# A change to a kernel

A Trainium2 kernel in Tile. Each change is traced through the code before it is run; then its result is given, and at the end why.

## The inputs

From the reference program:

~~~python
D_MODEL = 1024
BATCH = 1
SEQ = 1024
DEPTH = 1
MIX_WIDTH = D_MODEL
FOX_WIDTH = MIX_WIDTH // 2
FOX_HEAD_DIM = 64
FOX_HEADS = FOX_WIDTH // FOX_HEAD_DIM
GLA_WIDTH = MIX_WIDTH - FOX_WIDTH
GLA_HEADS = 4
GLA_VAL_DIM = GLA_WIDTH // GLA_HEADS
GLA_KEY_DIM = GLA_VAL_DIM // 2
GLA_KEY_WIDTH = GLA_HEADS * GLA_KEY_DIM
GLA_GATE_RANK = 16
GLA_GATE_TEMP = 16.0
GLA_CHUNK = 64
Q_BLOCK = 128
D_FF = ((8 * D_MODEL // 3 + 255) // 256) * 256
LN_EPS = 1e-5
RMS_EPS = 1e-6
N_MOD = 6
DEEPNORM_ALPHA = (2.0 * DEPTH) ** 0.25
DEEPNORM_BETA = (8.0 * DEPTH) ** -0.25
IN_SPLITS = [
    FOX_WIDTH,
    FOX_WIDTH,
    FOX_WIDTH,
    FOX_HEADS,
    GLA_KEY_WIDTH,
    GLA_KEY_WIDTH,
    GLA_WIDTH,
    GLA_GATE_RANK,
    GLA_WIDTH,
]
IN_WIDTH = sum(IN_SPLITS)
kernel_name = "hymba_fox_gla_deepnorm_adaln_layer"
_drawn_inputs = setup_inputs
def setup_inputs(seed: int = 0) -> dict:
    key = jax.random.key(seed)
    ks = jax.random.split(key, 17)
    f32 = jnp.float32
    nrm = lambda k, shape, s: (jax.random.normal(k, shape, f32) * s)
    return {
        "x": nrm(ks[0], (BATCH, SEQ, D_MODEL), 1.0),
        "c": nrm(ks[1], (BATCH, D_MODEL), 1.0),
        "w_c": nrm(ks[2], (D_MODEL, N_MOD * D_MODEL), 0.3 * D_MODEL ** -0.5),
        "b_c": nrm(ks[3], (N_MOD * D_MODEL,), 0.02),
        "w_in": nrm(ks[4], (D_MODEL, IN_WIDTH), D_MODEL ** -0.5),
        "b_f": nrm(ks[5], (FOX_HEADS,), 0.1),
        "w_a2": nrm(ks[6], (GLA_GATE_RANK, GLA_KEY_WIDTH), GLA_GATE_RANK ** -0.5),
        "b_a": nrm(ks[7], (GLA_KEY_WIDTH,), 0.1),
        "g_gla": 1.0 + nrm(ks[8], (GLA_WIDTH,), 0.02),
        "w_o": nrm(ks[9], (MIX_WIDTH, D_MODEL), DEEPNORM_BETA * MIX_WIDTH ** -0.5),
        "ln1_g": 1.0 + nrm(ks[10], (D_MODEL,), 0.02),
        "ln1_b": nrm(ks[11], (D_MODEL,), 0.02),
        "w_gate": nrm(ks[12], (D_MODEL, D_FF), D_MODEL ** -0.5),
        "w_up": nrm(ks[13], (D_MODEL, D_FF), D_MODEL ** -0.5),
        "w_down": nrm(ks[14], (D_FF, D_MODEL), DEEPNORM_BETA * D_FF ** -0.5),
        "ln2_g": 1.0 + nrm(ks[15], (D_MODEL,), 0.02),
        "ln2_b": nrm(ks[16], (D_MODEL,), 0.02),
    }
def setup_inputs(seed=0):
    import zlib
    import numpy as np
    out = dict(_drawn_inputs(seed))
    spreads = {}
    factors = {'b_f': 27.486,
     'b_a': 4.432,
     'g_gla': 21.652,
     'ln1_g': 2.77,
     'ln1_b': 2.673,
     'ln2_g': 23.059,
     'ln2_b': 23.18}
    for name, (base, spread) in spreads.items():
        noise = np.random.default_rng([zlib.crc32(name.encode()), seed]).standard_normal(out[name].shape)
        drawn = base * np.exp(spread * noise) if base else spread * noise
        out[name] = jnp.asarray(drawn.astype(out[name].dtype))
    for name, factor in factors.items():
        out[name] = (out[name] * factor).astype(out[name].dtype)
    return out
~~~

## The kernel

This version passes the check below. Parts that the changes do not touch are left out, as marked.

~~~python
from contextlib import ExitStack
import concourse.bass as bass
import concourse.tile as tile
from concourse import bass_utils, mybir
from concourse.masks import make_identity
from concourse._compat import with_exitstack
F32 = mybir.dt.float32
F32R = mybir.dt.float32r
U8 = mybir.dt.uint8
I32 = mybir.dt.int32
AF = mybir.ActivationFunctionType
ALU = mybir.AluOpType
P = 128
D = 1024
S = 1024
NK = D // P
NT = S // P
FOX_H = 8
GLA_H = 4
GATE_TEMP = 16.0
D_FF = 2816
NF = D_FF // P
LN_EPS = 1e-5
RMS_EPS = 1e-6
ALPHA = 2.0 ** 0.25
C_FQ, C_FK, C_FV, C_FF = 0, 512, 1024, 1536
C_GQ, C_GK, C_GV, C_GA, C_GR = 1544, 1800, 2056, 2568, 2584
# ... lines 28 to 51 left out
):
    nc = tc.nc
    xr = x[0]
    outr = out[0]
    cp = ctx.enter_context(tc.tile_pool(name="consts", bufs=1))
    wp = ctx.enter_context(tc.tile_pool(name="weights", bufs=3))
    sp = ctx.enter_context(tc.tile_pool(name="slots", bufs=1))
    mp = ctx.enter_context(tc.tile_pool(name="small", bufs=2))
    pp = ctx.enter_context(tc.tile_pool(name="psum", bufs=1, space=bass.MemoryType.PSUM))
    dp = ctx.enter_context(tc.tile_pool(name="scratch", bufs=1, space=bass.MemoryType.DRAM))
    uid = [0]
    def nm(s):
        uid[0] += 1
        return f"{s}_{uid[0]}"
    def slot(i, shape=(1024,), dt=F32, name="t"):
        return sp.tile([P, *shape], dt, tag=f"s{i}", name=nm(name))
    def bank(tag, name="ps"):
        return pp.tile([P, 512], F32, tag=tag, name=nm(name))
    def wide(tag, name="pw"):
        return pp.tile([P, 1024], F32, tag=tag, name=nm(name))
    def wtile(kind, shape, dt):
        return wp.tile([P, *shape], dt, tag=kind, name=nm(kind))
    def split(dst_hi, dst_lo, src):
        nc.scalar.copy(dst_hi, src)
        nc.vector.tensor_tensor(dst_lo, src, dst_hi.bitcast(F32), op=ALU.subtract)
    def load_split(shape, src):
        raw = wtile("raw", shape, F32)
        nc.sync.dma_start(raw, src)
        hi = wtile("hi", shape, F32R)
        lo = wtile("lo", shape, F32R)
        split(hi, lo, raw)
        return hi, lo
    def mm3(ps, lh, ll, rh, rl, start, stop):
        nc.tensor.matmul(ps, lh, rh, start=start, stop=False)
        nc.tensor.matmul(ps, lh, rl, start=False, stop=False)
        nc.tensor.matmul(ps, ll, rh, start=False, stop=stop)
    def dump(name, ap):
        if dbg is not None and name in dbg:
            nc.sync.dma_start(dbg[name], ap)
    ident = cp.tile([P, P], F32, name="ident")
    make_identity(nc, ident)
    ones = cp.tile([P, P], F32, name="ones")
    nc.vector.memset(ones, 1.0)
    half_neg = cp.tile([P, 4], F32, name="half_neg")
    nc.vector.memset(half_neg, -0.5)
    vrows = cp.tile([64, P], F32, name="vrows")
    nc.vector.memset(vrows, 0.0)
    nc.sync.dma_start(vrows[48:56, :], c.rearrange("o (k p) -> (o k) p", p=P))
    nc.sync.dma_start(vrows[0:48, :], b_c.rearrange("(m p) -> m p", p=P))
    nc.sync.dma_start(vrows[56:58, :], b_a.rearrange("(m p) -> m p", p=P))
    vps = wide("w1", "vps")
    nc.tensor.transpose(vps[:, 0:64], vrows, ident[0:64, 0:64])
    cols = cp.tile([P, 64], F32, name="cols")
    nc.vector.tensor_copy(cols, vps[:, 0:64])
    mcol = cp.tile([P, 4, 8], F32, name="mcol")
    cmask_f = mp.tile([P, P], F32, tag="mh", name="cmask_f", bufs=1)
    nc.gpsimd.affine_select(
        cmask_f, ones, pattern=[[1, P]], compare_op=ALU.is_ge, fill=0.0, base=0, channel_multiplier=-1
    )
    cmask = cp.tile([P, P], U8, name="cmask")
    nc.vector.tensor_copy(cmask, cmask_f)
    wc_v = w_c.rearrange("(k p) (m n) -> p k m n", p=P, n=D)
    uh, ul = [], []
    sacc = [bank(f"b{i}", "sacc") for i in range(4)]
    w0 = wide("w0", "sacc")
    sacc += [w0[:, 0:512], w0[:, 512:1024]]
    for j in range(NK):
        js = slice(j * P, (j + 1) * P)
        wc = []
        for g in range(2):
# ... lines 122 to 127 left out
        wh, wl = load_split((384,), w_in[js, C_GQ : C_GQ + 384])
        acc = mp.tile([P, 2 * P], F32, tag="m1", name=nm("macc"))
# ... lines 130 to 147 left out
        uf = slot(29 + j % 2, name="uf")
# ... lines 149 to 151 left out
        hi = slot(2 * j, dt=F32R, name="uh")
# ... lines 153 to 161 left out
    gq = [slot(16, name="gq"), slot(17, name="gq")]
    gk = [slot(18, name="gk"), slot(19, name="gk")]
    for m in range(3):
        dst = [gq[0], gq[1], gk[0]][m]
        for h in range(2):
            hs = slice(h * 512, (h + 1) * 512)
            if m < 2:
                nc.scalar.mul(dst[:, hs], sacc[2 * m + h], 0.125)
            else:
                nc.scalar.copy(dst[:, hs], sacc[2 * m + h])
    if stop == "mod":
        for i in range(8):
            dump(f"uh{i}", uh[i].bitcast(F32)); dump(f"ul{i}", ul[i].bitcast(F32))
        dump("gq0", gq[0]); dump("gq1", gq[1]); dump("gk0", gk[0])
        return
    pb = [0]
    def pbank(n=4, first=0):
        pb[0] += 1
        return bank(f"b{first + pb[0] % n}", "acc")
    def proj_feat(col, dst, scale, nb):
        wv = w_in[:, col : col + P].rearrange("(k p) n -> p k n", p=P)
        wh, wl = load_split((NK, P), wv)
        for h in range(2):
            hs = slice(h * 512, (h + 1) * 512)
            ps = pbank(nb)
            for k in range(NK):
                mm3(ps, wh[:, k, :], wl[:, k, :], uh[k][:, hs], ul[k][:, hs], k == 0, k == NK - 1)
            if scale == 1.0:
                nc.scalar.copy(dst[:, hs], ps)
            else:
                nc.scalar.mul(dst[:, hs], ps, scale)
    def proj_tok(col, n, nb, evac):
        ws = []
        for g in range(2):
            wv = w_in[g * 512 : (g + 1) * 512, col : col + n].rearrange("(k p) n -> p k n", p=P)
            ws.append(load_split((4, n), wv))
        for t in range(NT):
            ts = slice(t * P, (t + 1) * P)
            ps = pbank(nb)
            for k in range(NK):
                wh, wl = ws[k // 4]
                nc.tensor.matmul(ps[:, 0:n], uh[k][:, ts], wh[:, k % 4, :], start=k == 0, stop=False)
                nc.tensor.matmul(ps[:, 0:n], uh[k][:, ts], wl[:, k % 4, :], start=False, stop=False)
                nc.tensor.matmul(ps[:, 0:n], ul[k][:, ts], wh[:, k % 4, :], start=False, stop=k == NK - 1)
            evac(t, ps)
    grow_d = dp.tile([2, D], F32, name="grow_d")
    def mod_rest(m):
        acc = slot(28 + (m - 2), name="wacc")
        for k in range(NK):
            raw = wtile("raw", (D,), F32)
            nc.sync.dma_start(raw, w_c[k * P : (k + 1) * P, m * D : (m + 1) * D])
            if k == 0:
                nc.vector.tensor_scalar(acc, raw, cols[:, 48:49], None, op0=ALU.mult)
            else:
                nc.vector.scalar_tensor_tensor(
                    acc, raw, cols[:, 48 + k : 49 + k], acc, op0=ALU.mult, op1=ALU.add
                )
        ps = wide("w1", "mps")
        if m in (3, 4):
            for j in range(NK):
                nc.tensor.matmul(ps[:, j : j + 1], acc[:, j * P : (j + 1) * P], ones[:, 0:1], start=True, stop=True)
            bias = cols[:, 8 * m : 8 * m + 8]
            if m == 3:
                nc.vector.tensor_tensor(mcol[:, 2, :], ps[:, 0:8], bias, op=ALU.add)
            else:
                nc.vector.scalar_tensor_tensor(mcol[:, 3, :], ps[:, 0:8], 1.0, bias, op0=ALU.add, op1=ALU.add)
        else:
            row = slot(32, name="grow")
            brow = slot(33, name="brow")
            nc.sync.dma_start(brow[0:1, :], b_c[m * D : (m + 1) * D].rearrange("(o n) -> o n", o=1))
            for h in range(2):
                hs = slice(h * 512, (h + 1) * 512)
                nc.tensor.matmul(ps[0:1, hs], ones[:, 0:1], acc[:, hs], start=True, stop=True)
            nc.vector.scalar_tensor_tensor(row[0:1, :], ps[0:1, :], 1.0, brow[0:1, :], op0=ALU.add, op1=ALU.add)
            i = 0 if m == 2 else 1
            nc.sync.dma_start(grow_d[i : i + 1, :], row[0:1, :])
    proj_feat(C_GK + 128, gk[1], 1.0, 4)
    gv = [slot(20 + i, (2, 512), name="gv") for i in range(4)]
    ga_tok = cp.tile([P, NT, 16], F32, name="ga_tok")
    def gv_t(t):
        return gv[t // 2][:, t % 2, :]
    def evac_gv0(t, ps):
        nc.scalar.copy(gv_t(t)[:, 0:264], ps[:, 0:264])
    def evac_gv1(t, ps):
        nc.scalar.copy(gv_t(t)[:, 264:512], ps[:, 0:248])
        nc.scalar.copy(ga_tok[:, t, :], ps[:, 248:264])
# ... lines 248 to 254 left out
    def gr_t(t):
        return gr[t // 2][:, t % 2, :]
    def evac_gr(h):
        def f(t, ps):
            nc.scalar.activation(gr_t(t)[:, h * 256 : (h + 1) * 256], ps[:, 0:256], AF.Silu)
            if h == 1:
                nc.gpsimd.tensor_tensor(gr_t(t), gr_t(t), ggb, op=ALU.mult)
        return f
# ... lines 263 to 265 left out
    mod_rest(5)
    def log_sigmoid(ps, bias, t0, t1, t2, n=P):
        nc.vector.tensor_scalar(t0[0:n], ps[0:n], bias, 0.0, op0=ALU.add, op1=ALU.min)
        nc.scalar.activation(t1[0:n], ps[0:n], AF.Abs, bias=bias, scale=1.0)
        nc.scalar.activation(t1[0:n], t1[0:n], AF.Exp, scale=-1.0)
        nc.vector.tensor_scalar(t2[0:n], t1[0:n], 1.0, None, op0=ALU.add)
        nc.vector.scalar_tensor_tensor(t1[0:n], t2[0:n], 1.0, t1[0:n], op0=ALU.subtract, op1=ALU.subtract)
        nc.scalar.activation(t2[0:n], t2[0:n], AF.Ln)
        nc.vector.tensor_tensor(t0[0:n], t0[0:n], t2[0:n], op=ALU.subtract)
        nc.vector.tensor_tensor(t0[0:n], t0[0:n], t1[0:n], op=ALU.add)
    wa2 = cp.tile([16, 256], F32, name="wa2")
    nc.sync.dma_start(wa2, w_a2)
    rmask = cp.tile([P, S], F32, tag="c4b", name="rmask")
    nc.gpsimd.memset(rmask, 1.0)
    nc.gpsimd.memset(rmask.rearrange("p (n t) -> p n t", t=64)[:, :, 0:1], 0.0)
    gbuf = cp.tile([P, 1024], F32, tag="c4a", name="gbuf")
# ... lines 282 to 284 left out
    ssq = cp.tile([P, 2, NT, 2], F32, name="ssq")
    rms = cp.tile([P, 2, NT, 2], F32, name="rms")
    dec = cp.tile([P, 2, 16], F32, name="dec")
    dec12 = cp.tile([P, 2, 8], F32, name="dec12")
# ... lines 289 to 292 left out
    nc.scalar.copy(gaT[0:16, :], gps[0:16, :])
    def ch(t, i):
        return t.rearrange("p (n c t) -> p n c t", c=2, t=64)[:, :, i, :]
    gtmp = []
    for p in range(2):
        t0, t1, t2 = [slot(28 + (0, 3)[p] + i, name="gt") for i in range(3)] if p == 0 else [
            slot(31, name="gt"), slot(32, name="gt"), None]
        gtmp.append([t0, t1, t2])
    def gla_prep(p):
        aps = wide("w0", "aps")
        for h in range(2):
            hs = slice(h * 512, (h + 1) * 512)
            nc.tensor.matmul(aps[:, hs], wa2[:, p * P : (p + 1) * P], gaT[0:16, hs], start=True, stop=True)
        t0, t1, t2 = gtmp[p]
        if t2 is None:
            t2 = slot(33, name="gt")
            gtmp[p][2] = t2
        log_sigmoid(aps, cols[:, 56 + p : 57 + p], t0, t1, t2)
        nc.vector.tensor_tensor_scan(t1, rmask, t0, 0.0, op0=ALU.mult, op1=ALU.add)
        bl = t1.rearrange("p (n t) -> p n t", t=64)[:, :, 63:64]
        nc.scalar.activation(t0, t1, AF.Exp, scale=1.0 / GATE_TEMP)
        nc.vector.tensor_tensor(gq[p], gq[p], t0, op=ALU.mult)
        nc.scalar.activation(t2, t1, AF.Exp, scale=-1.0 / GATE_TEMP)
        nc.vector.tensor_tensor(t2, gk[p], t2, op=ALU.mult)
        nc.scalar.activation(dec[:, p, :], bl.rearrange("p n t -> p (n t)"), AF.Exp, scale=1.0 / GATE_TEMP)
        nc.vector.tensor_tensor(
            t0.rearrange("p (n t) -> p n t", t=64),
            bl.broadcast_to([P, 16, 64]),
            t1.rearrange("p (n t) -> p n t", t=64),
            op=ALU.subtract,
        )
        nc.scalar.activation(t0, t0, AF.Exp, scale=1.0 / GATE_TEMP)
        nc.vector.tensor_tensor(gk[p], gk[p], t0, op=ALU.mult)
        d2 = dec[:, p, :].rearrange("p (n c) -> p n c", c=2)
        nc.vector.tensor_tensor(dec12[:, p, :], d2[:, :, 0], d2[:, :, 1], op=ALU.mult)
        nc.vector.tensor_copy(ch(t1, 0), ch(gk[p], 0))
        nc.vector.tensor_copy(ch(t1, 1), ch(t2, 1))
        nc.vector.tensor_tensor(
            ch(gk[p], 0), ch(gk[p], 0), d2[:, :, 1:2].broadcast_to([P, 8, 64]), op=ALU.mult
        )
        nc.vector.tensor_copy(ch(t0, 0), ch(gq[p], 0))
        nc.vector.tensor_tensor(
            ch(t0, 1), ch(gq[p], 1), d2[:, :, 0:1].broadcast_to([P, 8, 64]), op=ALU.mult
        )
    def gla_pair(p, n):
        q2, k3, ki = gtmp[p]
        ns = slice(n * P, (n + 1) * P)
        at = wide("w0", "at")
        for h in range(2):
            r = slice(64 * h, 64 * h + 64)
            for half, kk in ((0, ki), (1, k3)):
                nc.tensor.matmul(
                    at[:, 512 * h + 64 * half : 512 * h + 64 * half + 64],
                    kk[r, ns],
                    gq[p][r, n * P + 64 * half : n * P + 64 * half + 64],
                    start=True,
                    stop=True,
                )
            nc.vector.copy_predicated(am[n % 2][h], cmask, at[:, 512 * h : 512 * h + P])
        o = bank("b2", "o")
        if n > 0:
            nc.tensor.matmul(o[:, 0:256], q2[:, ns], st[p], start=True, stop=False)
        for h in range(2):
            vs = gv_t(n)[:, (2 * p + h) * P : (2 * p + h + 1) * P]
            nc.tensor.matmul(o[:, h * P : (h + 1) * P], am[n % 2][h], vs, start=(n == 0), stop=(n == 0 or h == 1))
        if n < NT - 1:
            kt = wide("w1", "kt")
            nc.tensor.transpose(kt[:, 0:P], gk[p][:, ns], ident)
            kts = mp.tile([P, P], F32, tag="kts", name=nm("kts"))
            nc.scalar.copy(kts, kt[:, 0:P])
            kv = bank("b3", "kv")
            nc.tensor.matmul(kv[:, 0:256], kts, gv_t(n)[:, 2 * p * P : (2 * p + 2) * P], start=True, stop=True)
            for h in range(2):
                r = slice(64 * h, 64 * h + 64)
                cs = slice(h * P, (h + 1) * P)
                nc.vector.scalar_tensor_tensor(
                    st[p][r, cs], st[p][r, cs], dec12[r, p, n : n + 1], kv[r, cs], op0=ALU.mult, op1=ALU.add
                )
        osb = mp.tile([P, 256], F32, tag="m1", name=nm("osb"))
        nc.scalar.copy(osb, o[:, 0:256])
        sq = mp.tile([P, P], F32, tag="mh", name=nm("sq"), bufs=1)
        for h in range(2):
            nc.scalar.activation(sq, o[:, h * P : (h + 1) * P], AF.Square, accum_out=ssq[:, p, n, h : h + 1])
        nc.vector.tensor_scalar(
            ssq[:, p, n, :], ssq[:, p, n, :], 1.0 / P, RMS_EPS, op0=ALU.mult, op1=ALU.add
        )
        nc.gpsimd.tensor_tensor(rms[:, p, n, :], ssq[:, p, n, :], half_neg[:, 0:2], op=ALU.pow)
        for h in range(2):
            g = gr_t(n)[:, (2 * p + h) * P : (2 * p + h + 1) * P]
            nc.vector.scalar_tensor_tensor(
                g, osb[:, h * P : (h + 1) * P], rms[:, p, n, h : h + 1], g, op0=ALU.mult, op1=ALU.mult
            )
    fqk = {}
    FQ_SLOT = {0: (34, 35), 1: (36, 37), 2: (28, 29), 3: (30, 31)}
    def proj_qk(hp):
        q = slot(FQ_SLOT[hp][0], name="fq")
        k = slot(FQ_SLOT[hp][1], name="fk")
        proj_feat(C_FQ + hp * P, q, 0.125, 2)
        proj_feat(C_FK + hp * P, k, 1.0, 2)
        fqk[hp] = (q, k)
    for p in range(2):
        gla_prep(p)
    for n in range(NT):
        for p in range(2):
            gla_pair(p, n)
    proj_qk(0)
    proj_qk(1)
    proj_qk(2)
    proj_qk(3)
    if stop == "gla":
        for i in range(4):
            dump(f"og{i}", gr[i])
            dump(f"fq{i}", fqk[i][0]); dump(f"fk{i}", fqk[i][1])
        return
    vst = [slot(16 + t, (FOX_H, 2, 64), dt=F32R, name="vst") for t in range(NT)]
    ff_tok = cp.tile([P, NT, 8], F32, name="ff_tok")
    def evac_fv(g):
        def f(t, ps):
            src = ps[:, 0:256].rearrange("p (h d) -> p h d", d=64)
            hi = vst[t][:, 4 * g : 4 * g + 4, 0, :]
            lo = vst[t][:, 4 * g : 4 * g + 4, 1, :]
            nc.scalar.copy(hi, src)
            nc.vector.tensor_tensor(lo, src, hi.bitcast(F32), op=ALU.subtract)
            if g == 1:
                nc.scalar.copy(ff_tok[:, t, :], ps[:, 256:264])
        return f
    proj_tok(C_FV, 256, 2, evac_fv(0))
    proj_tok(C_FV + 256, 264, 2, evac_fv(1))
    bf = cp.tile([8, 1], F32, name="bf")
# ... lines 422 to 425 left out
    f0, f1, f2 = slot(32, name="f0"), slot(33, name="f1"), cp.tile([P, S], F32, tag="c4b", name="f2")
    log_sigmoid(fps, bf, f0, f1, f2, n=8)
# ... lines 428 to 430 left out
    nd = cp.tile([40, S], F32R, tag="c4a", name="nd")
    nc.scalar.copy(nd[0:8], f1[0:8])
    nc.vector.tensor_tensor(nd[32:40], f1[0:8], nd[0:8].bitcast(F32), op=ALU.subtract)
    smask = cp.tile([P, S], F32, tag="c4b", name="smask")
# ... lines 435 to 448 left out
    yp_d = dp.tile([S, D], F32, name="yp_d")
# ... lines 450 to 461 left out
        ts = slice(t * P, (t + 1) * P)
        ps = bank("b3", "yg")
# ... lines 464 to 468 left out
        yt = wtile("raw", (512,), F32)
# ... lines 470 to 472 left out
    for par in range(2):
        a1, a2, b1, b2 = [slot(8 + 4 * par + i, dt=F32R, name="stk") for i in range(4)]
        z = 64 - 64 * par
        nc.gpsimd.memset(a2[z : z + 64].bitcast(F32), 0.0)
        nc.gpsimd.memset(b2[z : z + 64].bitcast(F32), 0.0)
        nc.gpsimd.memset(a2[z : z + 2].bitcast(F32), 1.0)
        nc.gpsimd.memset(b2[z : z + 4].bitcast(F32), -1.0)
        stk.append((a1, a2, b1, b2))
    def fox_stack(h):
        par = h % 2
        fq, fk = fqk[h // 2]
        a1, a2, b1, b2 = stk[par]
        r = slice(64 * par, 64 * par + 64)
        o = slice(64 - 64 * par, 128 - 64 * par)
        z = 64 - 64 * par
        nc.gpsimd.tensor_scalar(a1[r], fq[r], 1.0, 1.0, op0=ALU.mult, op1=ALU.mult)
        nc.gpsimd.tensor_scalar(b1[r], fk[r], 1.0, 1.0, op0=ALU.mult, op1=ALU.mult)
        nc.vector.tensor_tensor(a1[o], fq[r], a1[r].bitcast(F32), op=ALU.subtract)
        nc.vector.tensor_tensor(b2[r], fk[r], b1[r].bitcast(F32), op=ALU.subtract)
        nc.sync.dma_start(a2[r].bitcast(F32), a1[r].bitcast(F32))
        nc.sync.dma_start(b1[o].bitcast(F32), b1[r].bitcast(F32))
        for i in range(2):
            nc.sync.dma_start(a2[z + 2 + i : z + 3 + i].bitcast(F32), nd[32 * i + h : 32 * i + h + 1].bitcast(F32))
            nc.sync.dma_start(b2[z + i : z + i + 1].bitcast(F32), nd[32 * i + h : 32 * i + h + 1].bitcast(F32))
    PSLOT = (32, 33, 34, 35)
    pcount = [0]
    tcount = [0]
    def fox_pair(h, i, of):
        a1, a2, b1, b2 = stk[h % 2]
        n = (2 * i + 2) * P
        ps_ = []
        for j in range(2):
            qb = 2 * i + j
            qs = slice(qb * P, (qb + 1) * P)
            nk = (qb + 1) * P
            sc = wide(f"w{qb % 2}", "sc")
# ... lines 509 to 514 left out
            sm = mp.tile([P, 4], F32, tag="sm", name=nm("sm"), bufs=6)
# ... lines 516 to 551 left out
        tmp = mp.tile([P, 256], F32, tag="m1", name=nm("pvt"))
        nc.scalar.copy(tmp[r, :], pv[o, 0:256])
        nc.vector.tensor_tensor(of[r, i * 256 : (i + 1) * 256], pv[r, 0:256], tmp[r, :], op=ALU.add)
    ofh, ofl = [], []
# ... lines 556 to 558 left out
    for h in range(FOX_H):
        hp = h // 2
# ... lines 561 to 566 left out
        if h % 2 == 1:
            OS = {0: (36, 37), 1: (28, 29), 2: (30, 31), 3: (24, 25)}[hp]
# ... lines 569 to 575 left out
    if stop == "fox":
        for i in range(4):
            dump(f"oh{i}", ofh[i].bitcast(F32)); dump(f"ol{i}", ofl[i].bitcast(F32))
            dump(f"gh{i}", ogh[i].bitcast(F32)); dump(f"gl{i}", ogl[i].bitcast(F32))
        for i in range(8):
            t = slot(8 + i)
            nc.sync.dma_start(t, yp_d[i * P : (i + 1) * P, :])
            dump(f"yg{i}", t)
        return
    tc2 = [0]
    def tmp512(name):
        tc2[0] += 1
        return cp.tile([P, 512], F32, tag=("c4a", "c4b")[tc2[0] % 2], name=nm(name))
    def bcast(i, v, name):
        t = slot(i, name=name)
        nc.sync.dma_start(t, v.partition_broadcast(P))
        return t
    def layer_norm(r, g, b):
        bs = mp.tile([P, 2, 6], F32, tag="bs", name=nm("bs"), bufs=3)
        for h in range(2):
            nc.vector.bn_stats(bs[:, h, :], r[:, h * 512 : (h + 1) * 512])
        mv = mp.tile([P, 4], F32, tag="mv", name=nm("mv"), bufs=3)
        nc.vector.bn_aggr(mv[:, 0:2], bs)
        nc.vector.tensor_scalar(mv[:, 1:2], mv[:, 1:2], LN_EPS, None, op0=ALU.add)
        nc.gpsimd.tensor_tensor(mv[:, 2:3], mv[:, 1:2], half_neg[:, 0:1], op=ALU.pow)
        nc.vector.scalar_tensor_tensor(r, r, mv[:, 0:1], g, op0=ALU.subtract, op1=ALU.mult)
        nc.vector.scalar_tensor_tensor(r, r, mv[:, 2:3], b, op0=ALU.mult, op1=ALU.add)
    gm = bcast(8, grow_d[0, :], "gm")
    l1g = bcast(9, ln1_g, "l1g")
    l1b = bcast(10, ln1_b, "l1b")
    x1_d = dp.tile([S // 2, D], F32, name="x1_d")
    x1s = {}
    def woproj_fox(wf, h, t, r, yp):
        ts = slice(t * P, (t + 1) * P)
        hs = slice(h * 512, (h + 1) * 512)
        ps = bank(f"b{t % 2 + 2}", "yo")
        for k in range(4):
            wh, wl = wf[k // 2]
            nc.tensor.matmul(ps, ofh[k][:, ts], wh[:, k % 2, :], start=k == 0, stop=False)
            nc.tensor.matmul(ps, ofh[k][:, ts], wl[:, k % 2, :], start=False, stop=False)
            nc.tensor.matmul(ps, ofl[k][:, ts], wh[:, k % 2, :], start=False, stop=k == 3)
        nc.vector.tensor_tensor(yp[:, hs], ps, yp[:, hs], op=ALU.add)
        nc.gpsimd.tensor_tensor(yp[:, hs], yp[:, hs], gm[:, hs], op=ALU.mult)
        nc.vector.scalar_tensor_tensor(r[:, hs], r[:, hs], ALPHA, yp[:, hs], op0=ALU.mult, op1=ALU.add)
    def mixer_out(half):
        rt, yt = [], []
        for q in range(4):
            t = 4 * half + q
            r = slot(11 + q + 4 * half, name="r")
            nc.sync.dma_start(r, xr[t * P : (t + 1) * P, :])
            rt.append(r)
            y = slot((0, 1, 2, 3, 4, 5, 6, 7)[q + 4 * half], name="yp")
            nc.sync.dma_start(y, yp_d[t * P : (t + 1) * P, :])
            yt.append(y)
        for h in range(2):
            wf = [
                load_split(
                    (2, 512),
                    w_o[g * 256 : (g + 1) * 256, h * 512 : (h + 1) * 512].rearrange("(k p) n -> p k n", p=P),
                )
                for g in range(2)
            ]
            for q in range(4):
                woproj_fox(wf, h, 4 * half + q, rt[q], yt[q])
        for q in range(4):
            t = 4 * half + q
            layer_norm(rt[q], l1g, l1b)
            if half == 1:
                nc.sync.dma_start(x1_d[q * P : (q + 1) * P, :], rt[q])
        return rt
    U2 = (32, 33, 34, 35, 19, 20, 21, 22)
    def make_u2(half, rt):
        us = []
        for k2 in range(4):
            hi = slot(U2[2 * k2], (2, 512), dt=F32R, name="u2h")
            lo = slot(U2[2 * k2 + 1], (2, 512), dt=F32R, name="u2l")
            for a in range(2):
                k = 2 * k2 + a
                ps = bank(f"b{a}", "u2p")
                for q in range(4):
                    nc.tensor.transpose(ps[:, q * P : (q + 1) * P], rt[q][:, k * P : (k + 1) * P], ident)
                uf = tmp512("uf")
                nc.scalar.activation(
                    uf, ps, AF.Identity, bias=mcol[:, 2, k : k + 1], scale=mcol[:, 3, k : k + 1]
                )
                split(hi[:, a, :], lo[:, a, :], uf)
                us.append((hi[:, a, :], lo[:, a, :]))
        return us
    HT = (0, 1, 2, 3, 4, 5, 6, 7, 23, 24, 25, 26, 27, 28, 29, 30, 31, 36, 37, 8, 9, 10)
    fc = [0]
    def ffn_up(us):
        ht = []
        for f2 in range(NF // 2):
            hh = slot(HT[2 * f2], (2, 512), dt=F32R, name="hh")
            hl = slot(HT[2 * f2 + 1], (2, 512), dt=F32R, name="hl")
            for a in range(2):
                f = 2 * f2 + a
                fs = slice(f * P, (f + 1) * P)
                ps = wide(f"w{fc[0] % 2}", "gu")
                fc[0] += 1
                for m, w in enumerate((w_gate, w_up)):
                    wh, wl = load_split((NK, P), w[:, fs].rearrange("(k p) n -> p k n", p=P))
                    for k in range(NK):
                        mm3(
                            ps[:, m * 512 : (m + 1) * 512], wh[:, k, :], wl[:, k, :], us[k][0], us[k][1],
                            k == 0, k == NK - 1,
                        )
                sg = tmp512("sg")
                nc.scalar.activation(sg, ps[:, 0:512], AF.Silu)
                nc.vector.tensor_tensor(sg, ps[:, 512:1024], sg, op=ALU.mult)
                split(hh[:, a, :], hl[:, a, :], sg)
                ht.append((hh[:, a, :], hl[:, a, :]))
        return ht
    def ffn_down(half, ht, rt, gf, l2g, l2b):
        if rt is None:
            rt = []
            for q in range(4):
                r = slot(11 + q, name="r2")
                nc.sync.dma_start(r, x1_d[q * P : (q + 1) * P, :])
                rt.append(r)
        for h in range(2):
            hs = slice(h * 512, (h + 1) * 512)
            ps = [bank(f"b{q}", "dn") for q in range(4)]
            for f2 in range(NF // 2):
                wh, wl = load_split(
                    (2, 512), w_down[f2 * 256 : (f2 + 1) * 256, hs].rearrange("(k p) n -> p k n", p=P)
                )
                for a in range(2):
                    f = 2 * f2 + a
                    for q in range(4):
                        qs = slice(q * P, (q + 1) * P)
                        hh, hl = ht[f]
                        st_, sp_ = f == 0, f == NF - 1
                        nc.tensor.matmul(ps[q], hh[:, qs], wh[:, a, :], start=st_, stop=False)
                        nc.tensor.matmul(ps[q], hh[:, qs], wl[:, a, :], start=False, stop=False)
                        nc.tensor.matmul(ps[q], hl[:, qs], wh[:, a, :], start=False, stop=sp_)
            for q in range(4):
                tmp = tmp512("tmp")
                nc.vector.tensor_tensor(tmp, ps[q], gf[:, hs], op=ALU.mult)
                nc.vector.scalar_tensor_tensor(
                    rt[q][:, hs], rt[q][:, hs], ALPHA, tmp, op0=ALU.mult, op1=ALU.add
                )
        for q in range(4):
            t = 4 * half + q
            layer_norm(rt[q], l2g, l2b)
            nc.sync.dma_start(outr[t * P : (t + 1) * P, :], rt[q])
    xa = mixer_out(0)
    ua = make_u2(0, xa)
    xb = mixer_out(1)
    ha = ffn_up(ua)
    ub = make_u2(1, xb)
    gf = bcast(15, grow_d[1, :], "gf")
    l2g = bcast(16, ln2_g, "l2g")
    l2b = bcast(17, ln2_b, "l2b")
    ffn_down(0, ha, xa, gf, l2g, l2b)
    hb = ffn_up(ub)
    ffn_down(1, hb, None, gf, l2g, l2b)
_INS = ['x', 'c', 'w_c', 'b_c', 'w_in', 'b_f', 'w_a2', 'b_a', 'g_gla', 'w_o', 'ln1_g', 'ln1_b', 'w_gate', 'w_up',
        'w_down', 'ln2_g', 'ln2_b']
_OUTS = [((1, 1024, 1024), 'float32')]
def kernel(**inputs):
# ... lines 737 to 740 left out
    from concourse.bass_utils import run_bass_kernel_spmd as _run
    nc = _bacc.Bacc("TRN2", target_bir_lowering=False, num_devices=1)
    arrays, args = {}, []
    for name in _INS:
        a = _np.ascontiguousarray(inputs[name])
        arrays[f"in_{name}_dram"] = a
        args.append(nc.dram_tensor(f"in_{name}_dram", a.shape, _mybir.dt.from_np(a.dtype), kind="ExternalInput").ap())
    for i, (shape, dtype) in enumerate(_OUTS):
        dt = _mybir.dt.from_np(_np.dtype(dtype))
        args.append(nc.dram_tensor(f"out_{i}_dram", shape, dt, kind="ExternalOutput").ap())
# ... lines 751 to 756 left out
~~~

## The check

Each version is built for the chip and then run in the instruction-level simulator with its race detector on. The run must end, and the outputs must be finite and agree with the reference within bounds. A version can fail by a data race, a semaphore race, a deadlock, NaN or inf, wrong values, a read of memory that it has not written, or a refusal by the build. The simulator fills memory that was never written with NaN and refuses most reads of bytes that still belong to an earlier tile. Tile gives a tile its slot at its first write; tiles of one tag take their slots in the order in which the code first writes them, while other ready work may be reordered; a deadlock over slots is found when the kernel is built.

## Change 1, to the kernel above

~~~diff
--- before.py
+++ after.py
@@ -94,16 +94,18 @@
     nc.vector.memset(ones, 1.0)
     half_neg = cp.tile([P, 4], F32, name="half_neg")
     nc.vector.memset(half_neg, -0.5)
-    vrows = cp.tile([64, P], F32, name="vrows")
+    vrows = cp.tile([96, P], F32, name="vrows")
     nc.vector.memset(vrows, 0.0)
     nc.sync.dma_start(vrows[48:56, :], c.rearrange("o (k p) -> (o k) p", p=P))
     nc.sync.dma_start(vrows[0:48, :], b_c.rearrange("(m p) -> m p", p=P))
     nc.sync.dma_start(vrows[56:58, :], b_a.rearrange("(m p) -> m p", p=P))
+    nc.sync.dma_start(vrows[64:72, :], ln1_g.rearrange("(m p) -> m p", p=P))
+    nc.sync.dma_start(vrows[72:80, :], ln1_b.rearrange("(m p) -> m p", p=P))
     vps = wide("w1", "vps")
-    nc.tensor.transpose(vps[:, 0:64], vrows, ident[0:64, 0:64])
-    cols = cp.tile([P, 64], F32, name="cols")
-    nc.vector.tensor_copy(cols, vps[:, 0:64])
-    mcol = cp.tile([P, 4, 8], F32, name="mcol")
+    nc.tensor.transpose(vps[:, 0:96], vrows, ident[0:96, 0:96])
+    cols = cp.tile([P, 96], F32, name="cols")
+    nc.vector.tensor_copy(cols, vps[:, 0:96])
+    mcol = cp.tile([P, 6, 8], F32, name="mcol")
     cmask_f = mp.tile([P, P], F32, tag="mh", name="cmask_f", bufs=1)
     nc.gpsimd.affine_select(
         cmask_f, ones, pattern=[[1, P]], compare_op=ALU.is_ge, fill=0.0, base=0, channel_multiplier=-1
@@ -178,18 +180,21 @@
     def pbank(n=4, first=0):
         pb[0] += 1
         return bank(f"b{first + pb[0] % n}", "acc")
+    def load_feat(col):
+        return load_split((NK, P), w_in[:, col : col + P].rearrange("(k p) n -> p k n", p=P))
+    def proj_half(w, dst, h, scale, nb):
+        hs = slice(h * 512, (h + 1) * 512)
+        ps = pbank(nb)
+        for k in range(NK):
+            mm3(ps, w[0][:, k, :], w[1][:, k, :], uh[k][:, hs], ul[k][:, hs], k == 0, k == NK - 1)
+        if scale == 1.0:
+            nc.scalar.copy(dst[:, hs], ps)
+        else:
+            nc.scalar.mul(dst[:, hs], ps, scale)
     def proj_feat(col, dst, scale, nb):
-        wv = w_in[:, col : col + P].rearrange("(k p) n -> p k n", p=P)
-        wh, wl = load_split((NK, P), wv)
-        for h in range(2):
-            hs = slice(h * 512, (h + 1) * 512)
-            ps = pbank(nb)
-            for k in range(NK):
-                mm3(ps, wh[:, k, :], wl[:, k, :], uh[k][:, hs], ul[k][:, hs], k == 0, k == NK - 1)
-            if scale == 1.0:
-                nc.scalar.copy(dst[:, hs], ps)
-            else:
-                nc.scalar.mul(dst[:, hs], ps, scale)
+        w = load_feat(col)
+        for h in range(2):
+            proj_half(w, dst, h, scale, nb)
     def proj_tok(col, n, nb, evac):
         ws = []
         for g in range(2):
@@ -225,6 +230,9 @@
                 nc.vector.tensor_tensor(mcol[:, 2, :], ps[:, 0:8], bias, op=ALU.add)
             else:
                 nc.vector.scalar_tensor_tensor(mcol[:, 3, :], ps[:, 0:8], 1.0, bias, op0=ALU.add, op1=ALU.add)
+                nc.vector.tensor_tensor(mcol[:, 4, :], cols[:, 72:80], mcol[:, 3, :], op=ALU.mult)
+                nc.vector.tensor_tensor(mcol[:, 4, :], mcol[:, 2, :], mcol[:, 4, :], op=ALU.add)
+                nc.vector.tensor_tensor(mcol[:, 5, :], mcol[:, 3, :], cols[:, 64:72], op=ALU.mult)
         else:
             row = slot(32, name="grow")
             brow = slot(33, name="brow")
@@ -325,13 +333,13 @@
         nc.vector.tensor_tensor(gk[p], gk[p], t0, op=ALU.mult)
         d2 = dec[:, p, :].rearrange("p (n c) -> p n c", c=2)
         nc.vector.tensor_tensor(dec12[:, p, :], d2[:, :, 0], d2[:, :, 1], op=ALU.mult)
-        nc.vector.tensor_copy(ch(t1, 0), ch(gk[p], 0))
-        nc.vector.tensor_copy(ch(t1, 1), ch(t2, 1))
-        nc.vector.tensor_tensor(
+        nc.gpsimd.tensor_scalar(ch(t1, 0), ch(gk[p], 0), 1.0, 1.0, op0=ALU.mult, op1=ALU.mult)
+        nc.gpsimd.tensor_scalar(ch(t1, 1), ch(t2, 1), 1.0, 1.0, op0=ALU.mult, op1=ALU.mult)
+        nc.gpsimd.tensor_tensor(
             ch(gk[p], 0), ch(gk[p], 0), d2[:, :, 1:2].broadcast_to([P, 8, 64]), op=ALU.mult
         )
-        nc.vector.tensor_copy(ch(t0, 0), ch(gq[p], 0))
-        nc.vector.tensor_tensor(
+        nc.gpsimd.tensor_scalar(ch(t0, 0), ch(gq[p], 0), 1.0, 1.0, op0=ALU.mult, op1=ALU.mult)
+        nc.gpsimd.tensor_tensor(
             ch(t0, 1), ch(gq[p], 1), d2[:, :, 0:1].broadcast_to([P, 8, 64]), op=ALU.mult
         )
     def gla_pair(p, n):
@@ -384,21 +392,33 @@
             )
     fqk = {}
     FQ_SLOT = {0: (34, 35), 1: (36, 37), 2: (28, 29), 3: (30, 31)}
-    def proj_qk(hp):
+    def qk_units(hp):
         q = slot(FQ_SLOT[hp][0], name="fq")
         k = slot(FQ_SLOT[hp][1], name="fk")
-        proj_feat(C_FQ + hp * P, q, 0.125, 2)
-        proj_feat(C_FK + hp * P, k, 1.0, 2)
         fqk[hp] = (q, k)
-    for p in range(2):
-        gla_prep(p)
+        us = []
+        for col, dst, scale in ((C_FQ + hp * P, q, 0.125), (C_FK + hp * P, k, 1.0)):
+            w = []
+            for h in range(2):
+                def f(w=w, col=col, dst=dst, scale=scale, h=h):
+                    if not w:
+                        w.append(load_feat(col))
+                    proj_half(w[0], dst, h, scale, 2)
+                us.append(f)
+        return us
+    units = qk_units(0) + qk_units(1)
+    gla_prep(0)
+    units.pop(0)()
+    gla_prep(1)
+    units.pop(0)()
     for n in range(NT):
         for p in range(2):
             gla_pair(p, n)
-    proj_qk(0)
-    proj_qk(1)
-    proj_qk(2)
-    proj_qk(3)
+        if units:
+            units.pop(0)()
+    for hp in (2, 3):
+        for f in qk_units(hp):
+            f()
     if stop == "gla":
         for i in range(4):
             dump(f"og{i}", gr[i])
@@ -487,8 +507,8 @@
         z = 64 - 64 * par
         nc.gpsimd.tensor_scalar(a1[r], fq[r], 1.0, 1.0, op0=ALU.mult, op1=ALU.mult)
         nc.gpsimd.tensor_scalar(b1[r], fk[r], 1.0, 1.0, op0=ALU.mult, op1=ALU.mult)
-        nc.vector.tensor_tensor(a1[o], fq[r], a1[r].bitcast(F32), op=ALU.subtract)
-        nc.vector.tensor_tensor(b2[r], fk[r], b1[r].bitcast(F32), op=ALU.subtract)
+        nc.gpsimd.tensor_tensor(a1[o], fq[r], a1[r].bitcast(F32), op=ALU.subtract)
+        nc.gpsimd.tensor_tensor(b2[r], fk[r], b1[r].bitcast(F32), op=ALU.subtract)
         nc.sync.dma_start(a2[r].bitcast(F32), a1[r].bitcast(F32))
         nc.sync.dma_start(b1[o].bitcast(F32), b1[r].bitcast(F32))
         for i in range(2):
@@ -590,61 +610,66 @@
         t = slot(i, name=name)
         nc.sync.dma_start(t, v.partition_broadcast(P))
         return t
-    def layer_norm(r, g, b):
-        bs = mp.tile([P, 2, 6], F32, tag="bs", name=nm("bs"), bufs=3)
-        for h in range(2):
-            nc.vector.bn_stats(bs[:, h, :], r[:, h * 512 : (h + 1) * 512])
-        mv = mp.tile([P, 4], F32, tag="mv", name=nm("mv"), bufs=3)
+    def ln_stats(r, half, bs):
+        nc.vector.bn_stats(bs[:, half, :], r[:, half * 512 : (half + 1) * 512])
+    def ln_scale(bs):
+        mv = mp.tile([P, 4], F32, tag="mv", name=nm("mv"), bufs=4)
         nc.vector.bn_aggr(mv[:, 0:2], bs)
         nc.vector.tensor_scalar(mv[:, 1:2], mv[:, 1:2], LN_EPS, None, op0=ALU.add)
         nc.gpsimd.tensor_tensor(mv[:, 2:3], mv[:, 1:2], half_neg[:, 0:1], op=ALU.pow)
-        nc.vector.scalar_tensor_tensor(r, r, mv[:, 0:1], g, op0=ALU.subtract, op1=ALU.mult)
-        nc.vector.scalar_tensor_tensor(r, r, mv[:, 2:3], b, op0=ALU.mult, op1=ALU.add)
-    gm = bcast(8, grow_d[0, :], "gm")
-    l1g = bcast(9, ln1_g, "l1g")
-    l1b = bcast(10, ln1_b, "l1b")
+        return mv
+    def new_bs():
+        return mp.tile([P, 2, 6], F32, tag="bs", name=nm("bs"), bufs=4)
     x1_d = dp.tile([S // 2, D], F32, name="x1_d")
-    x1s = {}
-    def woproj_fox(wf, h, t, r, yp):
-        ts = slice(t * P, (t + 1) * P)
-        hs = slice(h * 512, (h + 1) * 512)
-        ps = bank(f"b{t % 2 + 2}", "yo")
-        for k in range(4):
-            wh, wl = wf[k // 2]
-            nc.tensor.matmul(ps, ofh[k][:, ts], wh[:, k % 2, :], start=k == 0, stop=False)
-            nc.tensor.matmul(ps, ofh[k][:, ts], wl[:, k % 2, :], start=False, stop=False)
-            nc.tensor.matmul(ps, ofl[k][:, ts], wh[:, k % 2, :], start=False, stop=k == 3)
-        nc.vector.tensor_tensor(yp[:, hs], ps, yp[:, hs], op=ALU.add)
-        nc.gpsimd.tensor_tensor(yp[:, hs], yp[:, hs], gm[:, hs], op=ALU.mult)
-        nc.vector.scalar_tensor_tensor(r[:, hs], r[:, hs], ALPHA, yp[:, hs], op0=ALU.mult, op1=ALU.add)
-    def mixer_out(half):
+    XS = ((8, 9, 10, 11), (4, 5, 6, 7))
+    YS = ((0, 1, 2, 3), (16, 17, 18, 19))
+    def mixer_loads(half):
         rt, yt = [], []
         for q in range(4):
             t = 4 * half + q
-            r = slot(11 + q + 4 * half, name="r")
+            r = slot(XS[half][q], name="r")
             nc.sync.dma_start(r, xr[t * P : (t + 1) * P, :])
             rt.append(r)
-            y = slot((0, 1, 2, 3, 4, 5, 6, 7)[q + 4 * half], name="yp")
+            y = slot(YS[half][q], name="yp")
             nc.sync.dma_start(y, yp_d[t * P : (t + 1) * P, :])
             yt.append(y)
-        for h in range(2):
+        return rt, yt
+    def mixer_out(half, rt, yt):
+        bs = [new_bs() for q in range(4)]
+        for h in range(2):
+            hs = slice(h * 512, (h + 1) * 512)
             wf = [
-                load_split(
-                    (2, 512),
-                    w_o[g * 256 : (g + 1) * 256, h * 512 : (h + 1) * 512].rearrange("(k p) n -> p k n", p=P),
-                )
+                load_split((2, 512), w_o[g * 256 : (g + 1) * 256, hs].rearrange("(k p) n -> p k n", p=P))
                 for g in range(2)
             ]
             for q in range(4):
-                woproj_fox(wf, h, 4 * half + q, rt[q], yt[q])
+                t = 4 * half + q
+                ts = slice(t * P, (t + 1) * P)
+                r, yp = rt[q], yt[q]
+                ps = bank(f"b{q % 2 + 2}", "yo")
+                for k in range(4):
+                    wh, wl = wf[k // 2]
+                    nc.tensor.matmul(ps, ofh[k][:, ts], wh[:, k % 2, :], start=k == 0, stop=False)
+                    nc.tensor.matmul(ps, ofh[k][:, ts], wl[:, k % 2, :], start=False, stop=False)
+                    nc.tensor.matmul(ps, ofl[k][:, ts], wh[:, k % 2, :], start=False, stop=k == 3)
+                nc.vector.tensor_tensor(yp[:, hs], ps, yp[:, hs], op=ALU.add)
+                nc.gpsimd.tensor_tensor(yp[:, hs], yp[:, hs], gm[:, hs], op=ALU.mult)
+                nc.vector.scalar_tensor_tensor(r[:, hs], r[:, hs], ALPHA, yp[:, hs], op0=ALU.mult, op1=ALU.add)
+                ln_stats(r, h, bs[q])
+                if h == 1:
+                    mv = ln_scale(bs[q])
+                    nc.vector.scalar_tensor_tensor(
+                        mv[:, 3:4], mv[:, 0:1], -1.0, mv[:, 2:3], op0=ALU.mult, op1=ALU.mult
+                    )
+                    nc.scalar.activation(r, r, AF.Identity, bias=mv[:, 3:4], scale=mv[:, 2:3])
+    def mixer_affine(half, rt):
         for q in range(4):
-            t = 4 * half + q
-            layer_norm(rt[q], l1g, l1b)
+            nc.gpsimd.tensor_tensor(rt[q], rt[q], l1g, op=ALU.mult)
+            nc.gpsimd.tensor_tensor(rt[q], rt[q], l1b, op=ALU.add)
             if half == 1:
                 nc.sync.dma_start(x1_d[q * P : (q + 1) * P, :], rt[q])
-        return rt
-    U2 = (32, 33, 34, 35, 19, 20, 21, 22)
-    def make_u2(half, rt):
+    U2 = (32, 33, 34, 35, 20, 21, 22, 23)
+    def make_u2(rt, mi):
         us = []
         for k2 in range(4):
             hi = slot(U2[2 * k2], (2, 512), dt=F32R, name="u2h")
@@ -656,15 +681,16 @@
                     nc.tensor.transpose(ps[:, q * P : (q + 1) * P], rt[q][:, k * P : (k + 1) * P], ident)
                 uf = tmp512("uf")
                 nc.scalar.activation(
-                    uf, ps, AF.Identity, bias=mcol[:, 2, k : k + 1], scale=mcol[:, 3, k : k + 1]
+                    uf, ps, AF.Identity, bias=mcol[:, mi, k : k + 1], scale=mcol[:, mi + 1, k : k + 1]
                 )
                 split(hi[:, a, :], lo[:, a, :], uf)
                 us.append((hi[:, a, :], lo[:, a, :]))
         return us
-    HT = (0, 1, 2, 3, 4, 5, 6, 7, 23, 24, 25, 26, 27, 28, 29, 30, 31, 36, 37, 8, 9, 10)
+    HT = (0, 1, 2, 3, 26, 27, 15, 12, 16, 17, 18, 19, 24, 25, 28, 29, 30, 31, 36, 37, 13, 14)
     fc = [0]
-    def ffn_up(us):
+    def ffn_up(us, between=()):
         ht = []
+        between = list(between)
         for f2 in range(NF // 2):
             hh = slot(HT[2 * f2], (2, 512), dt=F32R, name="hh")
             hl = slot(HT[2 * f2 + 1], (2, 512), dt=F32R, name="hl")
@@ -685,51 +711,89 @@
                 nc.vector.tensor_tensor(sg, ps[:, 512:1024], sg, op=ALU.mult)
                 split(hh[:, a, :], hl[:, a, :], sg)
                 ht.append((hh[:, a, :], hl[:, a, :]))
+            if between:
+                between.pop(0)()
         return ht
-    def ffn_down(half, ht, rt, gf, l2g, l2b):
-        if rt is None:
-            rt = []
-            for q in range(4):
-                r = slot(11 + q, name="r2")
-                nc.sync.dma_start(r, x1_d[q * P : (q + 1) * P, :])
-                rt.append(r)
+    def ffn_down(half, ht, rt, last):
+        bs = [new_bs() for q in range(4)]
         for h in range(2):
             hs = slice(h * 512, (h + 1) * 512)
-            ps = [bank(f"b{q}", "dn") for q in range(4)]
-            for f2 in range(NF // 2):
-                wh, wl = load_split(
-                    (2, 512), w_down[f2 * 256 : (f2 + 1) * 256, hs].rearrange("(k p) n -> p k n", p=P)
-                )
-                for a in range(2):
-                    f = 2 * f2 + a
-                    for q in range(4):
-                        qs = slice(q * P, (q + 1) * P)
-                        hh, hl = ht[f]
-                        st_, sp_ = f == 0, f == NF - 1
-                        nc.tensor.matmul(ps[q], hh[:, qs], wh[:, a, :], start=st_, stop=False)
-                        nc.tensor.matmul(ps[q], hh[:, qs], wl[:, a, :], start=False, stop=False)
-                        nc.tensor.matmul(ps[q], hl[:, qs], wh[:, a, :], start=False, stop=sp_)
-            for q in range(4):
+            if h == 0:
+                wide_ps = [wide(f"w{i}", "dn") for i in range(2)]
+                ps = [wide_ps[q // 2][:, (q % 2) * 512 : (q % 2 + 1) * 512] for q in range(4)]
+            else:
+                ps = [bank(f"b{q}", "dn") for q in range(4)]
+            def mms(f, q, wh, wl):
+                qs = slice(q * P, (q + 1) * P)
+                hh, hl = ht[f]
+                nc.tensor.matmul(ps[q], hh[:, qs], wh, start=f == 0, stop=False)
+                nc.tensor.matmul(ps[q], hh[:, qs], wl, start=False, stop=False)
+                nc.tensor.matmul(ps[q], hl[:, qs], wh, start=False, stop=f == NF - 1)
+            def evac(q):
                 tmp = tmp512("tmp")
                 nc.vector.tensor_tensor(tmp, ps[q], gf[:, hs], op=ALU.mult)
                 nc.vector.scalar_tensor_tensor(
                     rt[q][:, hs], rt[q][:, hs], ALPHA, tmp, op0=ALU.mult, op1=ALU.add
                 )
-        for q in range(4):
-            t = 4 * half + q
-            layer_norm(rt[q], l2g, l2b)
-            nc.sync.dma_start(outr[t * P : (t + 1) * P, :], rt[q])
-    xa = mixer_out(0)
-    ua = make_u2(0, xa)
-    xb = mixer_out(1)
-    ha = ffn_up(ua)
-    ub = make_u2(1, xb)
-    gf = bcast(15, grow_d[1, :], "gf")
-    l2g = bcast(16, ln2_g, "l2g")
-    l2b = bcast(17, ln2_b, "l2b")
-    ffn_down(0, ha, xa, gf, l2g, l2b)
-    hb = ffn_up(ub)
-    ffn_down(1, hb, None, gf, l2g, l2b)
+                if last:
+                    ln_stats(rt[q], h, bs[q])
+            nkeep = 4 if last and h == 1 else 0
+            for f2 in range(NF // 2 - nkeep):
+                wh, wl = load_split(
+                    (2, 512), w_down[f2 * 256 : (f2 + 1) * 256, hs].rearrange("(k p) n -> p k n", p=P)
+                )
+                for a in range(2):
+                    for q in range(4):
+                        mms(2 * f2 + a, q, wh[:, a, :], wl[:, a, :])
+            kept = []
+            for i in range(nkeep):
+                f2 = NF // 2 - nkeep + i
+                raw = wtile("raw", (2, 512), F32)
+                nc.sync.dma_start(raw, w_down[f2 * 256 : (f2 + 1) * 256, hs].rearrange("(k p) n -> p k n", p=P))
+                wh = slot(U2[2 * i], (2, 512), dt=F32R, name="wdh")
+                wl = slot(U2[2 * i + 1], (2, 512), dt=F32R, name="wdl")
+                split(wh, wl, raw)
+                kept.append((f2, wh, wl))
+            for q in range(4):
+                for f2, wh, wl in kept:
+                    for a in range(2):
+                        mms(2 * f2 + a, q, wh[:, a, :], wl[:, a, :])
+                evac(q)
+                if last and h == 1:
+                    out_norm(half, q, rt[q], bs[q])
+    def out_norm(half, q, r, bs=None):
+        if bs is None:
+            bs = new_bs()
+            for h in range(2):
+                ln_stats(r, h, bs)
+        mv = ln_scale(bs)
+        t = 4 * half + q
+        nc.vector.scalar_tensor_tensor(r, r, mv[:, 0:1], l2g, op0=ALU.subtract, op1=ALU.mult)
+        for h in range(2):
+            hs = slice(h * 512, (h + 1) * 512)
+            nc.vector.scalar_tensor_tensor(r[:, hs], r[:, hs], mv[:, 2:3], l2b[:, hs], op0=ALU.mult, op1=ALU.add)
+            nc.sync.dma_start(outr[t * P : (t + 1) * P, hs], r[:, hs])
+    xa, ya = mixer_loads(0)
+    gm = bcast(12, grow_d[0, :], "gm")
+    xb, yb = mixer_loads(1)
+    mixer_out(0, xa, ya)
+    ua = make_u2(xa, 4)
+    mixer_out(1, xb, yb)
+    l1g = bcast(13, ln1_g, "l1g")
+    l1b = bcast(14, ln1_b, "l1b")
+    ha = ffn_up(ua, [lambda: mixer_affine(0, xa), lambda: None, lambda: mixer_affine(1, xb)])
+    ub = make_u2(xb, 2)
+    gf = bcast(4, grow_d[1, :], "gf")
+    l2g = bcast(5, ln2_g, "l2g")
+    l2b = bcast(6, ln2_b, "l2b")
+    ffn_down(0, ha, xa, False)
+    hb = ffn_up(ub, [(lambda: None), (lambda: None)] + [(lambda q=q: out_norm(0, q, xa[q])) for q in range(4)])
+    xc = []
+    for q in range(4):
+        r = slot(8 + q, name="r2")
+        nc.sync.dma_start(r, x1_d[q * P : (q + 1) * P, :])
+        xc.append(r)
+    ffn_down(1, hb, xc, True)
 _INS = ['x', 'c', 'w_c', 'b_c', 'w_in', 'b_f', 'w_a2', 'b_a', 'g_gla', 'w_o', 'ln1_g', 'ln1_b', 'w_gate', 'w_up',
         'w_down', 'ln2_g', 'ln2_b']
 _OUTS = [((1, 1024, 1024), 'float32')]
~~~

### Trace

1. The diff, hunk by hunk.
 - `vrows` and `cols` grow to 96 rows/columns, `mcol` to six groups. Two DMAs fill rows 64-79, and the transpose in `w1` covers 96 columns.
 - `proj_feat` splits into `load_feat` and `proj_half` (`raw/hi/lo`, pbank).
 - `mod_rest(4)` writes `mcol[:, 4]` and `mcol[:, 5]`.
 - The tail of `gla_prep` moves to gpsimd.
 - `proj_qk` becomes `qk_units`, interleaved with gla (slots 34-37, b0/b1).
 - Two subtracts in `fox_stack` move to gpsimd.
 - LayerNorm splits; `bs` and `mv` go to 4 bufs.
 - Mixer slots, `U2` and `HT` are renumbered, and `ffn_up` gains callbacks.
 - `ffn_down` uses w0/w1 for h=0 and b0-b3 for h=1, and keeps four weight pairs in `U2` slots.
 - The driver is reordered.

2. Are all read bytes of `vrows` written? The memset covers 96 rows. DMAs cover 0-47, 48-55, 56-57, 64-71 and 72-79; the rest stay zero. `ident[0:96, 0:96]` matches K=96, and the 96 fp32 output columns take 384 bytes of one bank. `cols[:, 64:72]` is ln1_g and `cols[:, 72:80]` is ln1_b, in the k-by-p layout that `mcol[:, mi, k]` uses. Defined and consistent.

3. Is the folded affine right? Group 4 becomes `mcol 2 + ln1_b * mcol 3`, and group 5 becomes `mcol 3 * ln1_g`. With r normalised only, `scale*r + bias` equals (r*g + b)*(1+scale) + shift, the old value. Group 2 must be written by `mod_rest(3)` before `mod_rest(4)` reads it. Those calls are in left-out lines, so their order is not visible; the printed slots `28 + (m - 2)` at least number them upward. Both groups are consumed much later.

4. Interleaved units. `qk_units(0) + qk_units(1)` gives 8 closures. Two run around `gla_prep`, and n=0..5 take six, so none is lost by n=7. The default arguments bind `w`, `col`, `dst` and `h`. Unit 0 fills `w` and unit 1 reuses it; unit 2 has its own list. At most one weight pair is held while nothing else loads, against 3 bufs.
 Banks: `pbank(2)` gives b0 or b1, while `gla_pair` holds w0, w1, b2 and b3. No tag is shared, so an open accumulation group is not disturbed.

5. Does writing slot 34 between the two preps strike something `gla_prep(1)` still reads? It reads `wa2`, `gaT`, `cols`, `gq[1]`, `gk[1]`, `rmask`, `dec`, and slots 31, 32 and 33. `gq/gk` are 16-19. `gaT`'s allocation is left out. The printed code defers `slot(33)` until after the matmuls that read `gaT`, which suggests 33 is its slot; that stays an inference. Units 2 and 3 use `gtmp` slots 28-31 only after the loop. Nothing printed collides.

6. Gpsimd in `gla_prep`: all operands (`t0`, `t1`, `t2`, `gk`, `gq`, `dec`) are SBUF F32, so the PSUM ban does not apply. Multiplying twice by 1.0 is exact. `ch(t1, 0)` copies `gk` before `gk` is scaled in place, in program order. Each Q7 core touches its own 16 partitions, so the stale-read hazard between cores that the Trainium skill's GPSIMD Engine Reference describes needs a partition change, which these lines lack.

7. `fox_stack`: `a1[o]` is written from `fq[r]` and `a1[r]`. For par=0 the inputs are partitions 0-63 and the output 64-127. Both inputs share a start, and `a1[r]` was written by the preceding Pool op on the same partitions. The output, however, lies in other cores' partitions. The Trainium skill says each core works on its native 16 partitions for this op and does not say whether a shifted output is refused. Start 64 with 64 partitions is an ordinary aligned range, and the later reader is the matmul, behind a Tile semaphore. `b2[r]` is unshifted and `a1`'s F32R dtype matches the earlier Pool write. A residual doubt, not a demonstrated fault.

8. Slots at the tail.
 - xa 8-11, ya 0-3, gm 12, xb 4-7, yb 16-19, `U2` 32-35 and 20-23, l1g/l1b 13/14. Live `ofh/ofl` are 36, 37, 28-31, 24, 25: disjoint.
 - ha trip f2=0: slots 0, 1, ya dead. f2=3: 15, 12, gm last read in `mixer_out(1)`. f2=4: 16, 17, yb dead. f2=6: 24, 25, `ofh` dead. f2=10: 13, 14.
 - Are l1g/l1b dead by then? `mixer_affine` runs after f2=0 and f2=2, so yes.
 - gf, l2g, l2b take 4-6 after `make_u2(xb)` and the `x1_d` store. xc takes 8-11 after `out_norm(0, q)` has stored xa.
 Every reuse follows its tenant's last reader in program order, so no cycle arises.

9. Values: `mixer_affine(0, xa)` follows `make_u2(xa, 4)`, which needs un-affined rows; the WAR is tracked. `mixer_affine(1, xb)` precedes `make_u2(xb, 2)`, which needs affined rows. `ffn_down(0)` uses affined xa; `x1_d` holds affined xb. `mv[:, 3:4]` is -mean*rstd, and `Identity` gives (r-mean)*rstd.

10. `ffn_down`: h=0 puts four groups in four 512-column halves, one 2 KiB bank each, so one group's `start` clears no neighbour's bits, by the zero-region rule of the skill's PSUM page. Last, h=1: f2=0..6 stream, kept f2=7..10 finish, f=0 starts, f=21 stops. Kept weights enter `U2` slots after `ffn_up(ub)` has consumed ub. Statistics for both halves are written in `evac` before `out_norm`.

11. `bs` when `last` is False: four tiles are never written. A slot comes at first write, so they take none. In `mixer_out`, four live `bs` match 4 bufs.

12. Space: slots 38*4096 = 155648, weights 9*4224 = 38016, printed consts about 12736, printed small tiles about 4160; 210560 against about 212,800 bytes. The slack is about 2.2 KiB before unseen tiles, and the growth is about 300 bytes. Unseen tiles keep the exact total open.

13. Weighing: no printed line yields a certain fault. The riskiest new access is `a1[o]` written on gpsimd from partitions `r`; equal input starts and a Tile-tracked reader close the data side. Next is slot 34 filled before `gla_prep(1)`, where the deferred `slot(33)` points to `gaT` elsewhere. The forecast is a pass.

Verdict before the run: it passes the check (chance of passing: 79 in 100).

### Result

The version passed the check.

## Why change 1 passed

A near version deadlocked:

~~~text
DeadlockException: Deadlock detected!
Tile gf_1241_7484 (needed by I-7485, InstDMACopy from kernel.py::612) is waiting for a slot of tag 's4' of pool 'slots' (bufs=1); all of that tag's slots are held by r_929_5434.
Tile l2g_1242_7486 (needed by I-7487, InstDMACopy from kernel.py::612) is waiting for a slot of tag 's5' of pool 'slots' (bufs=1); all of that tag's slots are held by r_931_5438.
Tile l2b_1243_7488 (needed by I-7489, InstDMACopy from kernel.py::612) is waiting for a slot of tag 's6' of pool 'slots' (bufs=1); all of that tag's slots are held by r_933_5442.
[cut]
~~~

From that version to this one:

~~~diff
--- before.py
+++ after.py
@@ -106,6 +106,5 @@
     cols = cp.tile([P, 96], F32, name="cols")
     nc.vector.tensor_copy(cols, vps[:, 0:96])
-    mcol = cp.tile([P, 4, 8], F32, name="mcol")
-    bcol = cp.tile([P, 8], F32, name="bcol")
+    mcol = cp.tile([P, 6, 8], F32, name="mcol")
     cmask_f = mp.tile([P, P], F32, tag="mh", name="cmask_f", bufs=1)
     nc.gpsimd.affine_select(
@@ -232,7 +231,7 @@
             else:
                 nc.vector.scalar_tensor_tensor(mcol[:, 3, :], ps[:, 0:8], 1.0, bias, op0=ALU.add, op1=ALU.add)
-                nc.vector.tensor_tensor(bcol, cols[:, 72:80], mcol[:, 3, :], op=ALU.mult)
-                nc.vector.tensor_tensor(mcol[:, 2, :], mcol[:, 2, :], bcol, op=ALU.add)
-                nc.vector.tensor_tensor(mcol[:, 3, :], mcol[:, 3, :], cols[:, 64:72], op=ALU.mult)
+                nc.vector.tensor_tensor(mcol[:, 4, :], cols[:, 72:80], mcol[:, 3, :], op=ALU.mult)
+                nc.vector.tensor_tensor(mcol[:, 4, :], mcol[:, 2, :], mcol[:, 4, :], op=ALU.add)
+                nc.vector.tensor_tensor(mcol[:, 5, :], mcol[:, 3, :], cols[:, 64:72], op=ALU.mult)
         else:
             row = slot(32, name="grow")
@@ -671,5 +670,5 @@
                 nc.sync.dma_start(x1_d[q * P : (q + 1) * P, :], rt[q])
     U2 = (32, 33, 34, 35, 20, 21, 22, 23)
-    def make_u2(half, rt):
+    def make_u2(rt, mi):
         us = []
         for k2 in range(4):
@@ -683,5 +682,5 @@
                 uf = tmp512("uf")
                 nc.scalar.activation(
-                    uf, ps, AF.Identity, bias=mcol[:, 2, k : k + 1], scale=mcol[:, 3, k : k + 1]
+                    uf, ps, AF.Identity, bias=mcol[:, mi, k : k + 1], scale=mcol[:, mi + 1, k : k + 1]
                 )
                 split(hi[:, a, :], lo[:, a, :], uf)
@@ -779,11 +778,10 @@
     xb, yb = mixer_loads(1)
     mixer_out(0, xa, ya)
-    ua = make_u2(0, xa)
+    ua = make_u2(xa, 4)
     mixer_out(1, xb, yb)
     l1g = bcast(13, ln1_g, "l1g")
     l1b = bcast(14, ln1_b, "l1b")
-    ha = ffn_up(ua, [lambda: None, lambda: mixer_affine(0, xa)])
-    ub = make_u2(1, xb)
-    mixer_affine(1, xb)
+    ha = ffn_up(ua, [lambda: mixer_affine(0, xa), lambda: None, lambda: mixer_affine(1, xb)])
+    ub = make_u2(xb, 2)
     gf = bcast(4, grow_d[1, :], "gf")
     l2g = bcast(5, ln2_g, "l2g")
~~~

The place most open to breaking was the lifetime of `l1g` and `l1b`, loaded by `bcast(13, ...)` and `bcast(14, ...)`. `HT` ends in `13, 14`, so the last trip of `ffn_up(ua, ...)`, f2=10, needs those slots for `hh` and `hl`. Their last reader must be written earlier, or at least not itself wait on something behind that trip. The third callback, `lambda: mixer_affine(1, xb)`, runs after f2=2, so it is written earlier.

The near version wrote `mixer_affine(1, xb)` after `ub = make_u2(1, xb)`, itself after `ffn_up`. There `hh` of f2=10 waits for slot 13, held by `l1g`. `mixer_affine(1, xb)` overwrites rows that `make_u2` must transpose first. `make_u2` needs `uf` buffers on tags `c4a`/`c4b`, both still held by the two `sg` tiles of f2=10, whose splits cannot write `hh`. That is a cycle.

The message shows `gf`, `l2g` and `l2b` waiting on `s4` to `s6`, held by `r_929`, `r_931` and `r_933`: likely three of the `xb` rows, kept by the affine that never ran. The slot 13 wait is likely in the cut part. The rule is one buffer per tag, from the `bufs=1` of the pool `slots`, and first writes in code order, from the check's text. The kernel before change 1 also reused the slots of `l1g`/`l1b`, 9 and 10, at f2=10, but `layer_norm` in `mixer_out(1)` had finished reading them before `ffn_up`.

On a chip. No chip run of this version is shown, and a pass in the simulator leaves that open.

The trace in hindsight. Step 8 decided it: it placed slots 13 and 14 at f2=10 and the affines after f2=0 and f2=2, so the right risk was closed, though step 13 ranked other accesses as riskiest.

Step 7 is false twice. "written by the preceding Pool op": the preceding one writes `b1[r]`; `a1[r]` comes one earlier. "lies in other cores' partitions": cores are counted from each operand's start, so with starts 0 and 64 core k reads 16k onward and writes 64+16k onward, its own share.

The pass settles that the build accepts the shifted output and that space suffices. Step 3 (order of `mod_rest` calls) and step 5 (`gaT` in slot 33) rested on inference about left-out lines; the result bears out the first, and does not show the second.

To carry over. When work is deferred past a loop that reuses single-buffer slots, check that the last reader of each reused tile is written before the trip that takes its slot, and that this reader does not itself wait on something written after that trip.
